# A change to a kernel

A Trainium2 kernel in raw Bass. Each change is traced through the code before it is run; then its result is given, and at the end why.

## The inputs

From the reference program:

~~~python
D_MODEL = 1024
BATCH = 1
SEQ = 128
DEPTH = 2
DEC_BATCH = 1
DEC_SEQ = 256
PAST_LEN = 128
GRID_W = 64
N_BRANCH = 4
BRANCH_W = D_MODEL // 4
POOL_GROUPS = 4
POOL_GC = BRANCH_W // POOL_GROUPS
POOL_WINDOWS = (2, 4, 8, 16)
DA_HEADS = 4
DA_HD = BRANCH_W // DA_HEADS
DA_D = DA_HD // 2
FT_GROUPS = 4
FT_GC = BRANCH_W // FT_GROUPS
MLA_HEADS = 4
MLA_NOPE = 64
MLA_ROPE = 32
MLA_V = 64
MLA_QK = MLA_NOPE + MLA_ROPE
Q_LORA = 192
KV_LORA = 128
FFN_HIDDEN = 2816
CONV_W = 3
ROPE_BASE = 10000.0
EPS = 1e-6
Q_BLOCK = 128
GATE_COLS = N_BRANCH * D_MODEL
POOL_COLS = BRANCH_W
DA_COLS = 3 * DA_HEADS * DA_HD
FT_COLS = BRANCH_W
MLA_COLS = Q_LORA + KV_LORA + MLA_ROPE
IN_COLS = GATE_COLS + POOL_COLS + DA_COLS + FT_COLS + MLA_COLS
IN_SPLITS = [GATE_COLS, GATE_COLS + POOL_COLS, GATE_COLS + POOL_COLS + DA_COLS,
             GATE_COLS + POOL_COLS + DA_COLS + FT_COLS]
kernel_name = 'hybrid_diffusion_prefix_trunk_step'
~~~

The reference program's inputs, by name, type and shape:

~~~text
x_prompt: float32 [1, 128, 1024]
x_sample: float32 [1, 256, 1024]
c: float32 [1, 1024]
c_ctx: float32 [1024]
cache_diff_k: float32 [1, 2, 128, 4, 64]
cache_diff_v: float32 [1, 2, 128, 4, 64]
cache_mla_ckv: float32 [1, 2, 128, 128]
cache_mla_krope: float32 [1, 2, 128, 32]
w_ada: float32 [2, 1024, 6144]
b_ada: float32 [2, 6144]
g_norm1: float32 [2, 1024]
g_norm2: float32 [2, 1024]
w_in: float32 [2, 1024, 5728]
pool_w: float32 [2, 4, 64, 64]
pool_scale: float32 [2, 256]
diff_qnorm: float32 [2, 32]
diff_knorm: float32 [2, 32]
diff_lambda: float32 [2, 4, 32]
diff_subln: float32 [2, 64]
mla_qa_norm: float32 [2, 192]
w_uq: float32 [2, 192, 384]
mla_kv_norm: float32 [2, 128]
w_ukv: float32 [2, 128, 512]
mla_qnorm: float32 [2, 96]
mla_knorm: float32 [2, 96]
w_branch: float32 [2, 4, 256, 1024]
w_out: float32 [2, 1024, 1024]
w_up: float32 [2, 1024, 5632]
conv_w: float32 [2, 3, 5632]
conv_b: float32 [2, 5632]
w_down: float32 [2, 2816, 1024]
~~~

## The kernel

This version passes the check below. Parts that the changes do not touch are left out, as marked.

~~~python
import math
from contextlib import ExitStack
import concourse.bass as bass
from concourse import mybir
F32 = mybir.dt.float32
F32R = mybir.dt.float32r
ACT = mybir.ActivationFunctionType
ALU = mybir.AluOpType
AX = mybir.AxisListType.X
P = 128
D = 1024
KD = D // P
DEPTH = 2
CTX, LAT, PAST = 128, 256, 128
L0 = CTX
TOK = CTX + LAT
GRID_W = 64
HEADS = 4
HD = 64
DAD = 32
QKW = 96
NOPE, ROPE, VW = 64, 32, 64
QL, KVL = 192, 128
FFN = 2816
FB = FFN // P
EPS = 1e-6
WINDOWS = (2, 4, 8, 16)
UNIT = KD * P
SLOTS = 4
U_MIX, U_GATE, U_BR, U_OUT, U_UP, U_DN = 13, 32, 8, 8, 2 * FB, 3 * KD
G0 = U_MIX
B0 = G0 + U_GATE
O0 = B0 + U_BR
P0 = O0 + U_OUT
D0 = P0 + U_UP
UNITS = D0 + U_DN
SKIP = 7
ADA = 48
HEAD = 16
START_ADA = 6
WARM = 11
CHUNK = (1, 0, 2, 3, 4, 5)
ADA_ORDER = ([(0, q, k) for q in range(6) for k in range(KD)]
# ... lines 44 to 47 left out
ADA_AT = {unit: c for c, unit in enumerate(ADA_ORDER)}
ATTN_ADA = (HEAD + KD, 72)
MIX_ADA = (7, 9, 10, 12)
NORM_ADA = (40, 88)
UP_ADA, DOWN_ADA, HOLE_ADA = 48, 56, 64
RING = [*range(16, 40), *range(48, 64), *range(72, 88)]
ADA_STEP = ([0] * 12 + [2, 0, 2, 2, 0, 2, 0, 2, 0, 2, 2, 2],) * 2
ADA_TAIL = (0, 0)
MOD_STEP = {18: 3}
STRIP = 32
PREP_GATES = 8
SCORE_BANK = (2, 3, 6, 7)
SINGLE = (16, 17)
UQ_BANK, UK_BANK = (3, 2, 6, 7), (2, 6, 7, 4)
FOURIER_BANK, POOL_BANK = (5, 2, 6), (3, 7)
STEPS = 24
MIX = ["xa0", "xa1", "q0", "q1", "k0", "k1", "xc0", "xc1", "v0", "v1", "cq", "ckv", "cqr"]
PJ = {n: i for i, n in enumerate(("xa0", "xa1", "xc0", "xc1", "q0", "q1", "k0", "k1", "cq", "ckv", "cqr"))}
SPLIT_ORDER = (0, 1, 4, 5, 2, 3, 6, 7)
SQUARES = 5
BRANCH = [(d, n) for d in range(2) for n in range(3)] + [(0, 3), (1, 3)] + [(d, n) for d in range(2, KD) for n in range(4)]
BRANCH_BANK = [(0, 1, 3, 6, 2, 4, 5)[use % 7] for use in range(len(BRANCH))]
OUT_BANK = (2, 5, 4, 0)
SUM_BANK = (4, 3)
GATED = 4
MERGED_AT = [BRANCH.index((d, 3)) + 1 for d in range(KD)]
HEAD_PARAMS = 8 + 8 + ADA
# ... lines 75 to 82 left out
PW = _n
SQUARED = ("q0", "q1", "k0", "k1", "cq", "ckv", "cqr")
CCOL = {n: (i * P, (i + 1) * P) for i, n in enumerate(("ones", "ident", "ones32", "ones64"))}
# ... lines 86 to 89 left out
CW = 11 * P
ROTATE = [j ^ 8 for j in range(32)]
TF_C = 2 * TOK
PAD = 8
PADDED = TOK + 3 * PAD
HALF_C, HALF_L = CTX // 2 + 1, LAT // 2 + 1
HALVES = HALF_C + HALF_L
TF_L = TF_C + 2 * HALF_C
TW = TF_L + 2 * 2 * HALF_L
HC = 2 * PAST + HEADS * HD + PAST + PAST
def mod_bank(layer, q):
    return (6, 0) if (layer, q) == (1, 2) else (7, 2 * P * (q % 2))
def score_bank(i, m):
    return SCORE_BANK[2 * (i % 2) + m] if i < 12 else SCORE_BANK[i % 2 if i not in SINGLE else 0]
def half(h):
    return slice(h % 2 * NOPE, h % 2 * NOPE + NOPE)
class Links:
    def __init__(self, eng, sem):
        self.eng, self.sem, self.n = eng, sem, 0
    def __call__(self, ins):
        self.n += 1
        return ins.then_inc(self.sem, 1)
    def wait(self, but=0):
        self.eng.wait_ge(self.sem, self.n - but)
def program(nc, stream, start_w, ada_w, start_ada, params, caches, consts, time_consts, x_in, cond,
            y_out, k_out, v_out, ckv_out, krope_out):
    ctx = ExitStack()
    with ctx:
        def tile(name, width, offset, dt=F32, parts=P):
            offset = -(-offset // 32) * 32
            return nc.alloc_sbuf_tensor_at(name, [parts, width], dt, offset=offset), offset + 4 * width
        def sem(name):
            return ctx.enter_context(nc.semaphore(name))
        def blocks(t, width=TOK):
            return t[:, :].rearrange("p (k t) -> p k t", t=width)
# ... lines 125 to 230 left out
        exps = wide_t[:, 4 * TOK:4 * TOK + 4 * 384].rearrange("p (a m k) -> p a m k", a=2, m=2)
        pts = (pt_t[:, :], pj_t[:, PJ["cq"] * TOK:PJ["cq"] * TOK + 3 * P])
# ... lines 233 to 237 left out
        wb = [(whi[s][:, :].rearrange("p (k m) -> p k m", m=P), wlo[s][:, :].rearrange("p (k m) -> p k m", m=P))
              for s in range(SLOTS)]
# ... lines 240 to 242 left out
        EPSC, NEGLAM, GSUB = small[:, 0:1], small[:, 1:2], small[:, 2:3]
        def pc(name, a=0, b=None, p0=0, p1=P):
            lo, hi = PCOL[name]
            return par[p0:p1, lo + a:(hi if b is None else lo + b)]
        def cc(name, p0=0, p1=P, a=0, b=None):
            lo, hi = CCOL[name]
            return cn[p0:p1, lo + a:(hi if b is None else lo + b)]
        def strip(g):
            return slice(32 * g, 32 * g + 32)
        def head_sums():
            return cn[:, CCOL["ones32"][0]:CCOL["ones32"][1]:4]
        def head_spread(g):
            return cn[strip(g), CCOL["spread"][0]:CCOL["spread"][1]]
        def row_spread(g):
            return cn[strip(g), CCOL["ident"][0] + 32 * g:CCOL["ident"][0] + 32 * g + 1].to_broadcast([32, QKW])
        bank = [ctx.enter_context(nc.psum_tensor(f"bank{i}", [P, 512], F32)) for i in range(8)]
        RANGES = ((0, CTX, 0), (L0, TOK, 1))
        TILES = (0, L0, L0 + P)
# ... lines 261 to 279 left out
        sq_ready, sq_summed, ss_done, rstd_ready, norm_full, norm_hi, norm_lo = (
            sem(n) for n in ("sq_ready", "sq_summed", "ss_done", "rstd_ready", "norm_full", "norm_hi", "norm_lo"))
# ... lines 282 to 295 left out
        scores_done, nm_ready, exp_done, probs_ready, turned, turned_out, av_done, av_out = (
            sem(n) for n in ("scores_done", "negmax_ready", "exp_done", "probs_ready", "turned", "turned_out",
                             "av_done", "av_out"))
        subsq, subss, subrs, sub_out = sem("sub_sq"), sem("sub_ss"), sem("sub_rstd"), sem("sub_out")
        br_hi, br_lo = sem("branch_hi"), sem("branch_lo")
        br_done, gated_ready, merged_ready, mrg_hi, mrg_lo = (
            sem(n) for n in ("branch_done", "gated_ready", "merged_ready", "merged_hi", "merged_lo"))
# ... lines 303 to 305 left out
        FROM = 1
# ... lines 307 to 309 left out
            def load_ada(n):
                c = RING[n]
                sp.wait_ge(ada_done, max(RING[n - 2] + 1, HEAD) if n >= 2 else HEAD)
                sp.dma_start(ada[n % 2][:, :], ada_w[c - HEAD:c - HEAD + 1, :, :].rearrange("a p n -> (a p) n")).then_inc(ada_loaded[n % 2], 16)
            def load_norm_ada(l, n):
                c = NORM_ADA[l] + n
                sp.dma_start(norm_ada[n][:, :], ada_w[c - HEAD:c - HEAD + 1, :, :].rearrange("a p n -> (a p) n")
                             ).then_inc(norm_ada_loaded[n // 4], 16)
            def load_hole_ada(n):
                c = HOLE_ADA + n
                sp.dma_start(heada[:, n], ada_w[c - HEAD:c - HEAD + 1, :, :].rearrange("a p n -> (a p) n")
                             ).then_inc(hole_ada_loaded[n // 4], 16)
# ... lines 322 to 337 left out
                def load_unit(u, i=0):
                    n = l * UNITS + i * SLOTS + u - SKIP
                    if n >= SLOTS:
                        sp.wait_ge(unit_done, FROM + SKIP + n - SLOTS + 1)
                    sp.dma_start(raw[n % SLOTS][:, :],
                                 stream[n:n + 1, :, :].rearrange("a p n -> (a p) n")
                                 ).then_inc(raw_loaded[n % SLOTS], 16)
                def load_params(c0, c1, done):
                    sp.dma_start(par[:, c0:c1], params[l:l + 1, :, c0:c1].rearrange("a p n -> (a p) n")).then_inc(done, 16)
# ... lines 347 to 416 left out
        def _(pool):
            nc.gpsimd.memset(small[:, 0:1], EPS).then_inc(eps_ready, 1)
            own = Links(pool, pool_own)
            for l in range(DEPTH):
                def sum_squares(n):
                    at = (l * 2 + n - 1) * SQUARES
                    pool.wait_ge(sq_ready, at + 2)
                    own(nc.gpsimd.tensor_tensor(wide[:, 0:2, :], wide[:, 0:2, :], wide[:, 2:4, :], ALU.add))
                    pool.wait_ge(sq_ready, at + 3)
                    own(nc.gpsimd.tensor_tensor(wide[:, 4, :], wide[:, 4, :], wide[:, 5, :], ALU.add))
                    own.wait(1)
                    own(nc.gpsimd.tensor_tensor(wide[:, 0, :], wide[:, 0, :], wide[:, 1, :], ALU.add))
                    own.wait()
                    nc.gpsimd.tensor_tensor(wide[:, 0, :], wide[:, 0, :], wide[:, 4, :], ALU.add).then_inc(sq_summed, 1)
# ... lines 431 to 483 left out
                for d in range(KD):
                    g = gated[d % GATED]
                    pool.wait_ge(gated_ready, FROM + l * KD * 4 + MERGED_AT[d])
                    if d >= 4:
                        pool.wait_ge(mrg_lo, l * KD + d - 3)
                    own(nc.gpsimd.tensor_tensor(g[:, 0:2, :], g[:, 0:2, :], g[:, 2:4, :], ALU.add))
                    own.wait()
# ... lines 491 to 493 left out
        def _(act):
            def A(out, in_, func, **kw):
                return nc.scalar.activation(out, in_, func, **kw)
            def logs():
                nc.scalar.preload_act_table_set("natural_log_exp_and_others")
            def tanhs():
                nc.scalar.preload_act_table_set("exp_and_others")
# ... lines 501 to 504 left out
            def square(k, n=2):
                A(wide[:, k:k + n, :], x[:, k:k + n, :], ACT.Square).then_inc(sq_ready, 1)
# ... lines 507 to 510 left out
            for l in range(DEPTH):
                def split(u, i=0):
                    n = l * UNITS + i * SLOTS + u - SKIP
                    s = n % SLOTS
                    act.wait_ge(raw_loaded[s], 16 * (n // SLOTS + 1))
                    if n >= SLOTS:
                        act.wait_ge(unit_done, FROM + SKIP + n - SLOTS + 1)
                    A(whi[s][:, :], raw[s][:, :], ACT.Copy).then_inc(hi_ready, 1)
                def rstds(items, after={}):
                    for i in range(len(items) + 1):
                        if i < len(items):
                            out, ss, width, ready, (semaphore, count) = items[i]
                            act.wait_ge(semaphore, count)
                            own(A(out, ss, ACT.Ln, scale=1.0 / width, bias=EPSC[0:out.shape[0]]))
                        if i >= 1:
                            out, ready = items[i - 1][0], items[i - 1][3]
                            own.wait(1 if i < len(items) else 0)
                            A(out, out, ACT.Exp, scale=-0.5).then_inc(ready, 1)
                        if i in after:
                            after[i]()
                def norm(n):
# ... lines 532 to 538 left out
                    for k in range(KD):
# ... lines 540 to 543 left out
                        for a, e, c in RANGES:
                            ins = A(ahi[:, k, a:e], wide[:, k, a:e], ACT.Identity, bias=shift[:, k, c:c + 1])
                        ins.then_inc(norm_hi, 1)
                def start_high(j):
                    act.wait_ge(start_w_loaded[j], 16)
                    A(start_hi[j][:, :], start_raw[j][:, :], ACT.Copy).then_inc(start_w_hi, 1)
                norm(0)
                if l == 0:
                    for u in range(SKIP, SKIP + 3):
                        split(u)
                for u in range(U_MIX):
# ... lines 555 to 559 left out
                    if u == U_MIX - 3:
                        rstds([(rs_t[:, 0:TOK], bank[2][:, 0:TOK], DAD, prs, (pss, l * 3 + 1))])
                    act.wait_ge(unit_done, FROM + l * UNITS + u + 1)
                    name = MIX[u]
                    if name in PJ:
                        rows = QKW if name == "cqr" else P
                        b = u if u < (3 if l else SKIP) else u % 2
                        A(pj[0:rows, PJ[name], :], bank[b][0:rows, 0:TOK], ACT.Copy).then_inc(mix_out, 1)
                    elif name == "v0":
                        A(val[:, 0:2, :], bank[u % 2][:, :].rearrange("p (t c) -> p t c", t=2), ACT.Copy).then_inc(mix_out, 1)
                    else:
                        A(val[:, 2, :], bank[u % 2][:, 0:2 * P], ACT.Copy).then_inc(mix_out, 1)
                    if name in SQUARED:
                        i, rows = SQUARED.index(name), NOPE if name == "cqr" else P
                        act.wait_ge(mix_out, l * U_MIX + u + 1)
                        A(wide[0:rows, i, :], pj[0:rows, PJ[name], :], ACT.Square).then_inc(psq, 1)
                def gate(g):
                    u = G0 + g
                    act.wait_ge(unit_done, FROM + l * UNITS + u + 1)
                    if g < PREP_GATES:
                        A(gates[g], bank[u % 2][:, 0:TOK], ACT.Copy).then_inc(gate_ready, 1)
                    else:
                        A(gates[g], bank[u % 2][:, 0:TOK], ACT.Tanh, scale=0.5).then_inc(gate_ready, 1)
# ... lines 583 to 587 left out
                for h in range(HEADS):
# ... lines 589 to 591 left out
                    act.wait_ge(uq_done, l * HEADS + h + 1)
                    A(qm[0:QKW, h, :], bank[4 + h][0:QKW, 0:TOK], ACT.Copy).then_inc(uq_out, 1)
                act.wait_ge(uq_out, (l + 1) * HEADS)
                A(wide[0:QKW, 0:4, :], qm[0:QKW, :, :], ACT.Square).then_inc(uqsq, 1)
# ... lines 596 to 598 left out
                act.wait_ge(vm_done, l * 2 + 1)
                A(vm[:, 0:2, :], bank[3][:, :].rearrange("p (t c) -> p t c", t=2), ACT.Copy).then_inc(vm_out, 1)
                act.wait_ge(uk_out, l * 5 + 1)
                act.wait_ge(kr_copied, (l + 1) * 2)
# ... lines 603 to 611 left out
                act.wait_ge(vm_done, l * 2 + 2)
                A(vm[:, 2:4, :], bank[3][:, :].rearrange("p (t c) -> p t c", t=2), ACT.Copy).then_inc(vm_out, 1)
                gate(5)
                split(G0 + 8)
                gate(6)
                split(G0 + 9)
                for t in range(3):
                    act.wait_ge(tm1_done, l * 3 + 1 + t)
                    A(fa[:, t, :], bank[FOURIER_BANK[t]][:, :], ACT.Copy).then_inc(tm1_out, 1)
                for b in range(2):
                    act.wait_ge(tm2_done, l * 4 + b + 1)
                    A(br[:, b, :], bank[POOL_BANK[b]][:, 0:TOK], ACT.Copy, scale=pc("pool_scale", b, b + 1)).then_inc(tm2_out, 1)
                gate(7)
                for b in range(2):
                    act.wait_ge(tm2_done, l * 4 + b + 3)
                    A(waves[b], bank[4 + b][:, :].rearrange("p (q c) -> p q c", q=2)[:, :, 0:HALVES], ACT.Copy).then_inc(fourier_read, 1)
                tanhs()
                def turn_out(i):
                    act.wait_ge(turned, l * STEPS + i + 1)
                    act.wait_ge(av_done, FROM + l * STEPS // 2 + i // 2)
                    n = P if (i // 4) % 3 == 0 else 3 * P
                    A(pts[i % 2][:, 0:n], bank[4][:, 0:n], ACT.Copy).then_inc(turned_out, 1)
                def split_branch(n):
                    b = SPLIT_ORDER[n]
                    A(branch_hi[b], br[:, b, :], ACT.Copy).then_inc(br_hi, 1)
                for i in range(STEPS):
                    if i >= 2:
                        turn_out(i - 2)
                    maps = 2 if i < 12 else 1
                    n = P if (i // 4) % 3 == 0 else 3 * P
                    act.wait_ge(nm_ready, l * STEPS + i + 1)
                    c = 8 + 8 * (i % 2)
                    for m in range(maps):
                        ins = A(exps[:, i % 2, m, 0:n], bank[score_bank(i, m)][:, 0:n], ACT.Exp,
# ... lines 646 to 671 left out
                turn_out(STEPS - 1)
                act.wait_ge(unit_done, FROM + l * UNITS + B0)
                act.wait_ge(av_out, FROM + (l + 1) * 6)
                split_branch(6)
                split_branch(7)
                split(B0 + 3)
                for d in range(KD + 1):
# ... lines 679 to 682 left out
                    if d >= 1:
                        act.wait_ge(merged_ready, l * KD + d)
                        A(mhi[:, d - 1, :], msum[:, (d - 1) % 4, :], ACT.Copy, scale=0.5).then_inc(mrg_hi, 1)
                for d in range(KD - 1):
                    if d in (2, 4, 6):
# ... lines 688 to 698 left out
                for i in range(FB // 2):
                    for j in range(2):
# ... lines 701 to 703 left out
                        split(u + 3, i)
                        act.wait_ge(unit_done, FROM + l * UNITS + i * SLOTS + u + 2)
                        act.wait_ge(mlp_lo, FROM + l * FB + i * 2 + j)
                        for m in range(2):
# ... lines 708 to 715 left out
                        A(ghi[:, i * 2 + j, :], f[:, 3, :],
                          ACT.Copy).then_inc(mlp_hi, 1)
                for u in range(3, U_DN + 1):
                    if u < U_DN:
# ... lines 720 to 732 left out
        def _(dve):
            V = nc.vector
# ... lines 735 to 757 left out
            for l in range(DEPTH):
                def split(u, i=0):
                    n = l * UNITS + i * SLOTS + u - SKIP
                    s = n % SLOTS
                    dve.wait_ge(hi_ready, n + 1)
                    V.tensor_tensor(wlo[s][:, :], raw[s][:, :], whi[s][:, :].bitcast(F32), ALU.subtract).then_inc(lo_ready, 1)
                def low(out, full, high):
                    return V.tensor_tensor(out, full, high.bitcast(F32), ALU.subtract)
                def modulation(at, q):
                    b, c0 = mod_bank(at, q)
                    k0, t0 = 8 * CHUNK[q], LAT if q == 4 else 0
                    dve.wait_ge(ada_done, ADA_AT[at, q, KD - 1] + 1)
                    own.wait()
                    V.transpose(rt_t[:, t0:t0 + KD * STRIP], bank[b][:, c0:c0 + KD * STRIP]).then_inc(mod_read, 1)
                    dve.wait_ge(mod_read, FROM + 6 * at + q + 1)
                    ins = V.tensor_tensor(mod[:, k0:k0 + KD, :], turned_mod[:, t0 // STRIP:t0 // STRIP + KD, 0:2],
                                          pc("b_ada", k0, k0 + KD).unsqueeze(2).to_broadcast([P, KD, 2]), ALU.add)
                    if q == 1:
                        ins.then_inc(shift_ready, 1)
                        dve.wait_ge(shift_ready, at)
                    elif q == 5:
                        ins.then_inc(gate2_ready, 1)
                    else:
                        own(ins)
                def scales(out, k0, gain):
                    own.wait()
                    own(V.scalar_tensor_tensor(out, mod[:, k0:k0 + KD, :], 1.0,
                                               pc(gain).unsqueeze(2).to_broadcast([P, KD, 2]), ALU.add, ALU.mult))
                def norm(n):
# ... lines 787 to 789 left out
                    for k in range(KD + 1):
# ... lines 791 to 797 left out
                        if k >= 1:
                            dve.wait_ge(norm_hi, (l * 2 + n) * KD + k)
                            for a, b, c in RANGES:
                                ins = V.scalar_tensor_tensor(alo[:, k - 1, a:b], wide[:, k - 1, a:b], shift[:, k - 1, c:c + 1],
                                                             ahi[:, k - 1, a:b].bitcast(F32), ALU.add, ALU.subtract)
                            ins.then_inc(norm_lo, 1)
                def start_low(j):
                    dve.wait_ge(start_w_hi, j + 1)
                    V.tensor_tensor(start_lo[j][:, :], start_raw[j][:, :], start_hi[j][:, :].bitcast(F32), ALU.subtract
                                    ).then_inc(start_w_lo, 1)
                def start_norm(j):
# ... lines 809 to 812 left out
                    if j < KD - 1:
                        turn.then_inc(start_read, 1)
                        dve.wait_ge(start_read, j + 1)
                    else:
# ... lines 817 to 845 left out
                def lambdas():
                    lam = pc("lam").rearrange("p (a b d) -> p a b d", a=2, b=2)
                    lp = lamp_t[:, :].rearrange("p (a d) -> p a d", a=2)
                    dve.wait_ge(par_loaded, 16 * l + 16)
                    own(V.tensor_tensor(lp, lam[:, :, 0, :], lam[:, :, 1, :], ALU.mult))
                    own.wait()
                    V.reduce_sum(small[:, 4:6], lp, AX).then_inc(lam_prod, 1)
                    dve.wait_ge(lam_exp, l + 1)
                    own(V.tensor_tensor(small[:, 1:2], small[:, 7:8], small[:, 6:7], ALU.subtract))
                    own.wait()
                    own(V.tensor_tensor(NEGLAM, NEGLAM, pc("lam_init"), ALU.subtract))
                    own(V.tensor_tensor(GSUB, pc("subln"), pc("one_minus_init"), ALU.mult))
# ... lines 858 to 941 left out
                def attention_out(i):
                    n, c0 = (2 if i < 12 else 6), TILES[(i // 4) % 3]
                    dve.wait_ge(av_done, FROM + (l * STEPS + i + 1) // 2)
                    V.tensor_copy(br[:, n:n + 2, c0:c0 + P],
                                  bank[5][:, 0:2 * P].rearrange("p (b t) -> p b t", b=2)).then_inc(av_out, 1)
                def low_branch(n):
                    b = SPLIT_ORDER[n]
                    dve.wait_ge(br_hi, l * 8 + n + 1)
                    low(brl[:, b, :], br[:, b, :], branch_hi[b]).then_inc(br_lo, 1)
                def maxima(i):
                    maps = 2 if i < 12 else 1
                    n = P if (i // 4) % 3 == 0 else 3 * P
                    c = 8 + 8 * (i % 2)
                    dve.wait_ge(scores_done, l * STEPS + i + 1)
                    for m in range(maps):
                        own(V.reduce_max(small[:, c + m:c + m + 1], bank[score_bank(i, m)][:, 0:n], AX))
                    own.wait()
                    V.tensor_scalar(small[:, c + 2:c + 2 + maps], small[:, c:c + maps],
                                    -(DAD if i < 12 else QKW) ** -0.5, None, ALU.mult).then_inc(nm_ready, 1)
                for i in range(STEPS):
# ... lines 962 to 974 left out
                    if i in (20, 21):
                        low_branch(i - 16)
                    dve.wait_ge(exp_done, l * STEPS + i + 1)
                    own(V.reciprocal(ri, su))
                    own.wait()
                    a0 = exps[:, i % 2, 0, 0:n]
                    if maps == 2:
                        own(V.tensor_tensor(ri[:, 1:2], ri[:, 1:2], NEGLAM, ALU.mult))
                        own(V.tensor_scalar(a0, a0, ri[:, 0:1], None, ALU.mult))
                        own.wait()
                        V.scalar_tensor_tensor(a0, exps[:, i % 2, 1, 0:n], ri[:, 1:2], a0, ALU.mult, ALU.add).then_inc(probs_ready, 1)
                    else:
                        V.tensor_scalar(a0, a0, ri[:, 0:1], None, ALU.mult).then_inc(probs_ready, 1)
# ... lines 988 to 1000 left out
                def merged_low(d):
                    dve.wait_ge(mrg_hi, l * KD + d + 1)
                    V.scalar_tensor_tensor(mlo[:, d, :], msum[:, d % 4, :], 0.5, mhi[:, d, :].bitcast(F32),
                                           ALU.mult, ALU.subtract).then_inc(mrg_lo, 1)
                for d, n in BRANCH:
                    if (d, n) == (1, 0):
# ... lines 1007 to 1011 left out
                    else:
                        dve.wait_ge(unit_done, FROM + l * UNITS + B0 + d + 1)
                    if d >= GATED:
                        dve.wait_ge(merged_ready, l * KD + d - GATED + 1)
# ... lines 1016 to 1027 left out
                def residual(d, b, gate0, done):
                    for a, e, c in RANGES:
                        ins = V.scalar_tensor_tensor(x[:, d, a:e], bank[b][:, a:e], mod[:, gate0 + d, c:c + 1], x[:, d, a:e],
                                                     ALU.mult, ALU.add)
                    ins.then_inc(done, 1)
                for d in range(KD):
                    dve.wait_ge(unit_done, FROM + l * UNITS + O0 + d + 1)
                    residual(d, OUT_BANK[d % 4], 16, x1_ready)
                    if d < KD - 1:
# ... lines 1037 to 1076 left out
                for d in range(KD):
# ... lines 1078 to 1080 left out
                    if d == KD - 1 and l < DEPTH - 1:
                        split(UNITS)
                        split(UNITS + 1)
                    dve.wait_ge(unit_done, FROM + l * UNITS + D0 + 3 * d + 3)
                    residual(d, d % 4, 40, x2_ready)
                if l < DEPTH - 1:
                    split(UNITS + 2)
        @block.tensor
        def _(pe):
            T = nc.tensor
            def modulate(w, c):
                at, q, k = ADA_ORDER[c]
                b, c0 = mod_bank(at, q)
                n = 2 * P
                for strip in range(4):
                    p0 = STRIP * strip
                    ins = T.matmul(bank[b][p0:p0 + STRIP, c0:c0 + n], conds[:, k, :], w[:, strip * n:(strip + 1) * n],
                                   start=k == 0, stop=k == KD - 1)
                ins.then_inc(ada_done, 1)
            def ring_ada(c0, c1):
                for c in range(c0, c1):
                    at, q, k = ADA_ORDER[c]
                    n = RING.index(c)
                    if k == 0 and (at, q) != (1, 2):
                        pe.wait_ge(mod_read, FROM + 6 * at + q)
                    pe.wait_ge(ada_loaded[n % 2], 16 * (n // 2 + 1))
                    modulate(ada[n % 2], c)
            def norm_units(l):
                pe.wait_ge(mod_read, FROM + 6 * l + 5)
                for n in range(KD):
                    if n % 4 == 0:
                        pe.wait_ge(norm_ada_loaded[n // 4], 64 * (l + 1))
                    modulate(norm_ada[n], NORM_ADA[l] + n)
            def hole_units():
                for n in range(KD):
                    if n % 4 == 0:
                        pe.wait_ge(hole_ada_loaded[n // 4], 64)
                    modulate(heada[:, n], HOLE_ADA + n)
            pe.wait_ge(ones_loaded, 16)
            for l in range(DEPTH):
                def unit_ready(u, i=0):
                    n = l * UNITS + i * SLOTS + u - SKIP
                    pe.wait_ge(hi_ready, n + 1)
                    pe.wait_ge(lo_ready, n + 1)
                def dense(out, u, ws, hi, lo, first=True, last=True):
                    s = (l * UNITS + u - SKIP) % SLOTS
                    n = len(ws)
                    for k, w in enumerate(ws):
                        T.matmul(out, wb[s][0][:, w, :], hi[k], start=first and k == 0, stop=False)
                        T.matmul(out, wb[s][0][:, w, :], lo[k], start=False, stop=False)
                        ins = T.matmul(out, wb[s][1][:, w, :], hi[k], start=False, stop=last and k == n - 1)
                    return ins
                HI = [ahi[:, k, :] for k in range(KD)]
                LO = [alo[:, k, :] for k in range(KD)]
                def group(u, banks, hi, lo, wait, lag=0):
                    half = KD // 2
                    outs = [bank[b][:, 0:TOK] for b in banks]
                    for k in range(KD):
                        wait(k)
                        for q in range(2):
                            if k == 0:
                                unit_ready(u + q)
                            ins = dense(outs[q], u + q, [k], hi[k:k + 1], lo[k:k + 1], k == 0, k == KD - 1)
                            if k == KD - 1:
                                ins.then_inc(unit_done, 1)
                        at = k - lag
                        if 0 <= at < half:
                            if at == 0:
                                unit_ready(u + 2)
                            dense(outs[2], u + 2, [at], hi[at:at + 1], lo[at:at + 1], at == 0, False)
                    dense(outs[2], u + 2, range(half, KD), hi[half:], lo[half:], first=False).then_inc(unit_done, 1)
                def square_sums(n):
                    out, at = bank[SUM_BANK[n]][:, 0:TOK], (l * 2 + n - 1) * SQUARES
                    pe.wait_ge(sq_summed, l * 2 + n)
                    T.matmul(out, cc("ones"), wide[:, 0, :], start=True, stop=False)
                    pe.wait_ge(sq_ready, at + SQUARES - 1)
                    T.matmul(out, cc("ones"), wide[:, KD - 2, :], start=False, stop=False)
                    pe.wait_ge(sq_ready, at + SQUARES)
                    T.matmul(out, cc("ones"), wide[:, KD - 1, :], start=False, stop=True).then_inc(ss_done, 1)
                def start_squares():
                    for _ in range(WARM):
                        T.matmul(bank[6][:, 0:P], cc("ones"), cc("ones"), start=True, stop=True)
                    for h in range(2):
                        pe.wait_ge(start_sq_sum, h + 1)
                        for k in (4 * h, 4 * h + 1):
                            ins = T.matmul(bank[4][:, 0:TOK], cc("ones"), wide[:, k, :], start=k == 0, stop=k == 5)
                    ins.then_inc(ss_done, 1)
                def start_modulate(j):
                    w = start_ada_buf[j % START_ADA]
                    pe.wait_ge(start_ada_loaded[j % START_ADA], 16 * (j // START_ADA + 1))
                    if j >= 1:
                        pe.wait_ge(start_read, j)
                    n = 2 * STRIP
                    for k in range(KD):
                        for strip in range(4):
                            p0, c = STRIP * strip, (k * 4 + strip) * n
                            ins = T.matmul(bank[7][p0:p0 + STRIP, j * n:(j + 1) * n], conds[:, k, :], w[:, c:c + n],
                                           start=k == 0, stop=k == KD - 1)
                    ins.then_inc(ada_done, 2)
                def start_products(j):
                    outs = [bank[u][:, 0:TOK] for u in range(SKIP)]
                    cols = [slice(u * P, (u + 1) * P) for u in range(SKIP)]
                    pe.wait_ge(start_w_hi, j + 1)
                    pe.wait_ge(norm_hi, j + 1)
                    for u in range(SKIP):
                        T.matmul(outs[u], start_hi[j][:, cols[u]], HI[j], start=j == 0, stop=False)
                    pe.wait_ge(start_w_lo, j + 1)
                    pe.wait_ge(norm_lo, j + 1)
                    for u in range(SKIP):
                        T.matmul(outs[u], start_hi[j][:, cols[u]], LO[j], start=False, stop=False)
# ... lines 1191 to 1193 left out
                if l == 0:
                    start_squares()
                    pe.wait_ge(cond_ready, 1)
                    start_modulate(0)
                    start_modulate(1)
                    for j in range(KD):
                        start_products(j)
                        if j + 2 < KD:
                            start_modulate(j + 2)
                else:
                    square_sums(0)
                    hole_units()
                    group(0, (0, 1, 2), HI, LO, lambda k: pe.wait_ge(norm_lo, l * 2 * KD + k + 1))
                def values(u):
                    unit_ready(u)
                    unit_ready(u + 1)
                    half = KD // 2
                    for t, c0 in enumerate(TILES):
                        if t != 1:
                            pe.wait_ge(mix_out, l * U_MIX + u - 1 + t // 2 if l or t else 1)
                        out = bank[(u + t // 2) % 2][:, (t % 2) * 2 * P:(t % 2) * 2 * P + 2 * P]
                        for k in range(KD):
                            h, lw = ahi[:, k, c0:c0 + P], alo[:, k, c0:c0 + P]
                            wh, wl = wv[(l * UNITS + u - SKIP + k // half) % SLOTS]
                            T.matmul(out, h, wh[:, k % half, :], start=k == 0, stop=False)
                            T.matmul(out, h, wl[:, k % half, :], start=False, stop=False)
                            ins = T.matmul(out, lw, wh[:, k % half, :], start=False, stop=k == KD - 1)
                            if t == 2 and k in (half - 1, KD - 1):
                                ins.then_inc(unit_done, 1)
                for u in range(3 if l else SKIP, U_MIX):
                    if MIX[u] == "v0":
                        values(u)
                    elif MIX[u] in PJ:
# ... lines 1227 to 1237 left out
                        unit_ready(u)
                        pe.wait_ge(mix_out, l * U_MIX + u - 1 if l or u > SKIP else 2)
                        dense(bank[u % 2][:, 0:TOK], u, range(KD), HI, LO).then_inc(unit_done, 1)
                    if l == 0 and MIX[u] != "v1" and u + (MIX[u] == "v0") in MIX_ADA:
                        c = HEAD + 2 * MIX_ADA.index(u + (MIX[u] == "v0"))
                        ring_ada(c, c + 2)
                def gate(g):
                    u = G0 + g
                    unit_ready(u)
                    if g < 2:
                        pe.wait_ge(mix_out, (l + 1) * U_MIX - 1 + g)
                    else:
                        pe.wait_ge(gate_ready, l * U_GATE + g - 1)
                    dense(bank[u % 2][:, 0:TOK], u, range(KD), HI, LO).then_inc(unit_done, 1)
                gate(0)
                pe.wait_ge(mod_read, FROM + 6 * l + 3)
                pe.wait_ge(psq, l * 7 + 7)
                T.matmul(bank[7][:, 0:TOK], cc("ones"), wide[:, 5, :], start=True, stop=True).then_inc(pss, 1)
                T.matmul(bank[6][:, 0:TOK], cc("ones"), wide[:, 4, :], start=True, stop=False)
                T.matmul(bank[6][:, 0:TOK], cc("ones", 0, NOPE), wide[0:NOPE, 6, :], start=False, stop=True).then_inc(pss, 1)
                gate(1)
                pe.wait_ge(prs, (l + 1) * 3)
# ... lines 1260 to 1263 left out
                for h in range(HEADS):
                    T.matmul(bank[4 + h][0:QKW, 0:TOK], pc("w_uq_b", h * QKW, (h + 1) * QKW, 0, NOPE), pj[0:NOPE, PJ["cqr"], :],
                             start=False, stop=True).then_inc(uq_done, 1)
                gate(2)
                wk = pc("w_ukv").rearrange("p (h c) -> p h c", h=HEADS)
                def latent_values(t):
                    src = ca[:, 512:512 + PAST] if t == 3 else pj[:, PJ["ckv"], TILES[t]:TILES[t] + P]
                    return T.matmul(bank[3][:, (t % 2) * 256:(t % 2) * 256 + 256].rearrange("p (h c) -> p h c", h=HEADS),
                                    src, wk[:, :, NOPE:], start=True, stop=True)
# ... lines 1273 to 1344 left out
                def pair_scores(i):
                    qt, b = (i // 4) % 3, i % 4 // 2
                    q0 = TILES[qt]
                    if i >= 1:
                        pe.wait_ge(exp_done, l * STEPS + i)
                    rows = [slice(r * DAD, (r + 1) * DAD) for r in range(4)]
                    qs = [pj[r, PJ["q0"] + b, q0:q0 + P] for r in rows]
                    for r in range(4):
                        keys = pj[rows[r], PJ["k0"] + b, 0:CTX] if qt == 0 else pj[rows[r], PJ["k0"] + b, L0:TOK]
                        ins = T.matmul(bank[SCORE_BANK[r]][:, 0:CTX if qt == 0 else LAT], qs[r], keys, start=True, stop=True)
                    if qt:
                        for r in range(4):
                            ins = T.matmul(bank[SCORE_BANK[r]][:, LAT:LAT + PAST], qs[r], ca[rows[r], b * PAST:(b + 1) * PAST],
                                           start=True, stop=True)
                    ins.then_inc(scores_done, 2)
                def scores(i):
                    qt, h = (i // 4) % 3, i % 4
                    q0 = TILES[qt]
                    q, out = qm[0:QKW, h, q0:q0 + P], bank[score_bank(i, 0)]
                    if qt == 0:
                        ins = T.matmul(out[:, 0:P], q, km[0:QKW, h, 0:CTX], start=True, stop=True)
                    else:
                        T.matmul(out[:, 0:LAT], q, km[0:QKW, h, L0:TOK], start=True, stop=True)
                        ins = T.matmul(out[:, LAT:LAT + PAST], q, kmp[0:QKW, h, :], start=True, stop=True)
                    ins.then_inc(scores_done, 1)
                def turn(i):
                    pe.wait_ge(probs_ready, l * STEPS + i + 1)
                    pe.wait_ge(turned_out, FROM + l * STEPS + i)
                    n = 1 if (i // 4) % 3 == 0 else 3
                    for k in range(n):
                        ins = T.transpose(bank[4][:, k * P:(k + 1) * P], exps[:, i % 2, 0, k * P:(k + 1) * P], cc("ident"))
                    ins.then_inc(turned, 1)
                def weigh(i):
                    qt, h0 = (i // 4) % 3, i % 4 - 1
                    pe.wait_ge(turned_out, FROM + l * STEPS + i + 1)
                    if h0 == 0:
                        pe.wait_ge(av_out, FROM + l * 6 + i // 4)
                    blocks_of = (0,) if qt == 0 else (1, 2, 3)
                    for k, t in enumerate(blocks_of):
                        for h in (h0, h0 + 1):
                            out = bank[5][(h % 2) * HD:(h % 2) * HD + HD, (h // 2) * P:(h // 2) * P + P]
                            hs = slice(h * HD, (h + 1) * HD)
                            if i >= 12:
                                v = vm[:, t, hs]
                            elif t < 3:
                                v = val[:, t, hs]
                            else:
                                v = ca[:, 256 + h * HD:256 + (h + 1) * HD]
                            ins = T.matmul(out, v, pt[h % 2][:, k, :], start=k == 0, stop=k == len(blocks_of) - 1)
                    ins.then_inc(av_done, 1)
                for i in range(STEPS):
# ... lines 1396 to 1399 left out
                    if i in SINGLE:
                        pe.wait_ge(exp_done, l * STEPS + i)
                        scores(i)
                    elif i >= 12 and i % 2 == 0:
                        pe.wait_ge(exp_done, l * STEPS + i)
                        if i == 18:
                            pe.wait_ge(subrs, (l + 1) * 2)
                        scores(i)
                        scores(i + 1)
                    elif i % 2 == 0:
                        pair_scores(i)
                    if i == 2:
                        pe.wait_ge(fourier_read, (l + 1) * 2)
                    if i >= 2:
                        turn(i - 2)
                    if i == 16:
                        pe.wait_ge(subsq, l + 1)
                        for b in range(2):
                            T.matmul(bank[(6, 3)[b]][:, 0:TOK], cc("ones64"), wide[:, b, :], start=True, stop=True).then_inc(subss, 1)
                    gate(PREP_GATES + i)
                    if i >= 3 and i % 2 == 1:
                        weigh(i - 2)
                    c = ATTN_ADA[l] + sum(ADA_STEP[l][:i])
                    ring_ada(c, c + ADA_STEP[l][i])
                c = ATTN_ADA[l] + sum(ADA_STEP[l])
                ring_ada(c, c + ADA_TAIL[l])
                turn(STEPS - 2)
                def branch(d, n):
# ... lines 1428 to 1439 left out
                    ins.then_inc(br_done if n < 3 else unit_done, 1)
                for d, n in BRANCH:
                    if n == 0:
                        unit_ready(B0 + d)
                    branch(d, n)
                    if (d, n) == (0, 0):
                        turn(STEPS - 1)
                    if (d, n) == (0, 2):
                        weigh(STEPS - 1)
                MH = [mhi[:, k, :] for k in range(KD)]
                ML = [mlo[:, k, :] for k in range(KD)]
                pe.wait_ge(gated_ready, FROM + (l + 1) * KD * 4 - 4)
                group(O0, OUT_BANK[0:3], MH, ML, lambda k: pe.wait_ge(mrg_lo, l * KD + k + 1), lag=2)
                pe.wait_ge(gated_ready, FROM + (l + 1) * KD * 4)
                for d in range(3, KD):
                    unit_ready(O0 + d)
                    if d >= SLOTS:
                        pe.wait_ge(x1_ready, FROM + l * KD + d - SLOTS + 1)
                    dense(bank[OUT_BANK[d % 4]][:, 0:TOK], O0 + d, range(KD), MH, ML).then_inc(unit_done, 1)
                square_sums(1)
                norm_units(l)
                group(P0, (0, 1, 2), HI, LO, lambda k: pe.wait_ge(norm_lo, (l * 2 + 1) * KD + k + 1))
                for j in range(3, SLOTS):
                    unit_ready(P0 + j)
                    dense(bank[j][:, 0:TOK], P0 + j, range(KD), HI, LO).then_inc(unit_done, 1)
                for i in range(U_UP // SLOTS - 1):
                    for j in range(SLOTS):
                        unit_ready(P0 + SLOTS + j, i)
                        pe.wait_ge((conv_g, conv_v)[j % 2], FROM + l * FB + i * 2 + 2 + j // 2)
                        dense(bank[j][:, 0:TOK], P0 + j, range(KD), HI, LO).then_inc(unit_done, 1)
                    if l < DEPTH - 1 and i in (1, 3, 5, 7):
                        ring_ada(UP_ADA + i - 1, UP_ADA + i + 1)
                for i in range(2):
                    for d in range(4):
# ... lines 1474 to 1486 left out
def _constants():
# ... lines 1488 to 1490 left out
    def put(name, a):
        cn[:a.shape[0], CCOL[name][0]:CCOL[name][0] + a.shape[1]] = a
# ... lines 1493 to 1500 left out
    half = 8
    inv = (np.float32(10000.0) ** (-np.arange(half, dtype=f) / f(half))).astype(f)
    t = np.arange(LAT)
    for name, fn in (("cos", np.cos), ("sin", np.sin)):
# ... lines 1505 to 1507 left out
        put(name, np.tile(np.concatenate([s * rows, rows, s * cols, cols]), (4, 1)))
# ... lines 1509 to 1523 left out
def kernel(**inputs):
# ... lines 1525 to 1529 left out
    def units(a, n):
        k = a.shape[0] // P
        return a.reshape(k, P, n, P).transpose(2, 1, 0, 3).reshape(n, P, k * P)
# ... lines 1533 to 1536 left out
    for l in range(DEPTH):
# ... lines 1538 to 1558 left out
        for c, (at, q, k) in enumerate(ADA_ORDER):
            if at == l:
                ada[c] = m[CHUNK[q], k]
        def put(name, a):
            a = np.asarray(a)
            par[l, :a.shape[0], PCOL[name][0]:PCOL[name][0] + a.shape[1]] = a
# ... lines 1565 to 1570 left out
        put("qn", np.tile(w["diff_qnorm"][l], 4)[:, None])
        put("kn", np.tile(w["diff_knorm"][l], 4)[:, None])
        put("subln", np.tile(w["diff_subln"][l], 2)[:, None])
# ... lines 1574 to 1604 left out
    outs = {"y_out": (P, KD * TOK), "k_out": (DEPTH, P, 2 * CTX), "v_out": (DEPTH, CTX, 256),
            "ckv_out": (DEPTH, KVL, CTX), "krope_out": (DEPTH, ROPE, CTX)}
    nc = bacc.Bacc("TRN2", target_bir_lowering=False, num_devices=1)
    args = {k: nc.dram_tensor(k, v.shape, F32, kind="ExternalInput").ap() for k, v in arrays.items()}
    args |= {k: nc.dram_tensor(k, v, F32, kind="ExternalOutput").ap() for k, v in outs.items()}
# ... lines 1610 to 1620 left out
~~~

## The check

Each version is built for the chip and then run in the instruction-level simulator with its race detector on. The run must end, and the outputs must be finite and agree with the reference within bounds. A version can fail by a data race, a semaphore race, a deadlock, NaN or inf, wrong values, a read of memory that it has not written, or a refusal by the build. The simulator fills memory that was never written with NaN and refuses most reads of bytes that still belong to an earlier tile.

## Change 1, to the kernel above

~~~diff
--- before.py
+++ after.py
@@ -630,7 +630,13 @@
                     act.wait_ge(turned, l * STEPS + i + 1)
                     act.wait_ge(av_done, FROM + l * STEPS // 2 + i // 2)
                     n = P if (i // 4) % 3 == 0 else 3 * P
-                    A(pts[i % 2][:, 0:n], bank[4][:, 0:n], ACT.Copy).then_inc(turned_out, 1)
+                    if i % 2 == 0:
+                        A(pts[0][:, 0:n], bank[4][:, 0:n], ACT.Copy).then_inc(turned_out, 1)
+                    elif n == P:
+                        A(pts[1][:, 0:P], bank[4][:, 3 * P:4 * P], ACT.Copy).then_inc(turned_out, 1)
+                    else:
+                        A(pts[1][:, 0:P], bank[4][:, 3 * P:4 * P], ACT.Copy)
+                        A(pts[1][:, P:3 * P], bank[5][:, 2 * P:4 * P], ACT.Copy).then_inc(turned_out, 1)
                 def split_branch(n):
                     b = SPLIT_ORDER[n]
                     A(branch_hi[b], br[:, b, :], ACT.Copy).then_inc(br_hi, 1)
@@ -1132,22 +1138,25 @@
                     return ins
                 HI = [ahi[:, k, :] for k in range(KD)]
                 LO = [alo[:, k, :] for k in range(KD)]
-                def group(u, banks, hi, lo, wait, lag=0):
+                def group(u, banks, hi, lo, wait_hi, wait_lo, lag=0):
                     half = KD // 2
                     outs = [bank[b][:, 0:TOK] for b in banks]
+                    parts = [wb[(l * UNITS + u + q - SKIP) % SLOTS] for q in range(3)]
                     for k in range(KD):
-                        wait(k)
-                        for q in range(2):
-                            if k == 0:
+                        at = k - lag
+                        now = [(q, k) for q in range(2)] + ([(2, at)] if 0 <= at < half else [])
+                        wait_hi(k)
+                        for q, c in now:
+                            if c == 0:
                                 unit_ready(u + q)
-                            ins = dense(outs[q], u + q, [k], hi[k:k + 1], lo[k:k + 1], k == 0, k == KD - 1)
-                            if k == KD - 1:
+                            T.matmul(outs[q], parts[q][0][:, c, :], hi[c], start=c == 0, stop=False)
+                        for q, c in now:
+                            T.matmul(outs[q], parts[q][1][:, c, :], hi[c], start=False, stop=False)
+                        wait_lo(k)
+                        for q, c in now:
+                            ins = T.matmul(outs[q], parts[q][0][:, c, :], lo[c], start=False, stop=q < 2 and c == KD - 1)
+                            if q < 2 and c == KD - 1:
                                 ins.then_inc(unit_done, 1)
-                        at = k - lag
-                        if 0 <= at < half:
-                            if at == 0:
-                                unit_ready(u + 2)
-                            dense(outs[2], u + 2, [at], hi[at:at + 1], lo[at:at + 1], at == 0, False)
                     dense(outs[2], u + 2, range(half, KD), hi[half:], lo[half:], first=False).then_inc(unit_done, 1)
                 def square_sums(n):
                     out, at = bank[SUM_BANK[n]][:, 0:TOK], (l * 2 + n - 1) * SQUARES
@@ -1203,7 +1212,8 @@
                 else:
                     square_sums(0)
                     hole_units()
-                    group(0, (0, 1, 2), HI, LO, lambda k: pe.wait_ge(norm_lo, l * 2 * KD + k + 1))
+                    group(0, (0, 1, 2), HI, LO, lambda k: pe.wait_ge(norm_hi, l * 2 * KD + k + 1),
+                          lambda k: pe.wait_ge(norm_lo, l * 2 * KD + k + 1))
                 def values(u):
                     unit_ready(u)
                     unit_ready(u + 1)
@@ -1369,10 +1379,12 @@
                     ins.then_inc(scores_done, 1)
                 def turn(i):
                     pe.wait_ge(probs_ready, l * STEPS + i + 1)
-                    pe.wait_ge(turned_out, FROM + l * STEPS + i)
+                    if i % 2 == 0 or i == 1:
+                        pe.wait_ge(turned_out, FROM + l * STEPS + i - i % 2)
                     n = 1 if (i // 4) % 3 == 0 else 3
                     for k in range(n):
-                        ins = T.transpose(bank[4][:, k * P:(k + 1) * P], exps[:, i % 2, 0, k * P:(k + 1) * P], cc("ident"))
+                        at = (4, k) if i % 2 == 0 else ((4, 3), (5, 2), (5, 3))[k]
+                        ins = T.transpose(bank[at[0]][:, at[1] * P:(at[1] + 1) * P], exps[:, i % 2, 0, k * P:(k + 1) * P], cc("ident"))
                     ins.then_inc(turned, 1)
                 def weigh(i):
                     qt, h0 = (i // 4) % 3, i % 4 - 1
@@ -1410,8 +1422,9 @@
                         pair_scores(i)
                     if i == 2:
                         pe.wait_ge(fourier_read, (l + 1) * 2)
-                    if i >= 2:
+                    if i >= 2 and i % 2 == 0:
                         turn(i - 2)
+                        turn(i - 1)
                     if i == 16:
                         pe.wait_ge(subsq, l + 1)
                         for b in range(2):
@@ -1449,7 +1462,8 @@
                 MH = [mhi[:, k, :] for k in range(KD)]
                 ML = [mlo[:, k, :] for k in range(KD)]
                 pe.wait_ge(gated_ready, FROM + (l + 1) * KD * 4 - 4)
-                group(O0, OUT_BANK[0:3], MH, ML, lambda k: pe.wait_ge(mrg_lo, l * KD + k + 1), lag=2)
+                group(O0, OUT_BANK[0:3], MH, ML, lambda k: pe.wait_ge(mrg_hi, l * KD + k + 1),
+                      lambda k: pe.wait_ge(mrg_lo, l * KD + k + 1), lag=2)
                 pe.wait_ge(gated_ready, FROM + (l + 1) * KD * 4)
                 for d in range(3, KD):
                     unit_ready(O0 + d)
@@ -1458,7 +1472,8 @@
                     dense(bank[OUT_BANK[d % 4]][:, 0:TOK], O0 + d, range(KD), MH, ML).then_inc(unit_done, 1)
                 square_sums(1)
                 norm_units(l)
-                group(P0, (0, 1, 2), HI, LO, lambda k: pe.wait_ge(norm_lo, (l * 2 + 1) * KD + k + 1))
+                group(P0, (0, 1, 2), HI, LO, lambda k: pe.wait_ge(norm_hi, (l * 2 + 1) * KD + k + 1),
+                      lambda k: pe.wait_ge(norm_lo, (l * 2 + 1) * KD + k + 1))
                 for j in range(3, SLOTS):
                     unit_ready(P0 + j)
                     dense(bank[j][:, 0:TOK], P0 + j, range(KD), HI, LO).then_inc(unit_done, 1)
~~~

### Trace

1. The hunks in order.
- `turn_out` (ScalarE): even i still copies `bank[4][:, 0:n]` into `pts[0]`. Odd i copies `bank[4][:, 384:512]`, and for n = 384 also `bank[5][:, 256:512]`, into `pts[1]`. `turned_out` is incremented on the last copy only.
- `group` (TensorE): the single `wait` splits into `wait_hi` and `wait_lo`. The three products per chunk are reordered, and `parts` picks the weight slots. It touches `unit_done`, `hi_ready`, `lo_ready`.
- The three callers add waits on `norm_hi` (twice) and `mrg_hi` (once).
- `turn`: the `turned_out` wait is kept for even i and for i = 1. Odd i transposes into (bank 4, block 3), (bank 5, block 2), (bank 5, block 3).
- The TensorE attention loop issues `turn(i - 2)` and `turn(i - 1)` at even i and no turn at odd i.

2. `group`, operands and flags. `dense` uses slot `(l * UNITS + u - SKIP) % SLOTS` for unit u+q, and `parts[q]` is the same expression. UNITS = 13+32+8+8+44+24 = 129; for l = 1, u = 0 the slots are 122%4 = 2, 3, 0. Each chunk still receives whi·hi, wlo·hi and whi·lo. `start=c == 0` falls on the first matmul of each output, and the three outputs sit in different banks. With lag = 2, q = 2 runs chunks 0 to 3 at k = 2 to 5, and the closing `dense(..., first=False)` adds chunks 4 to 7. `unit_done` still rises three times, in the order q = 0, 1, 2.

3. `group`, waits. Is `hi[c]` read early? ScalarE ends `norm` chunk k with `ins.then_inc(norm_hi, 1)`, and VectorE waits `norm_hi >= (l * 2 + n) * KD + k` for chunk k-1. Chunk k therefore completes at (2l+n)·8+k+1: 16+k+1 for l = 1, n = 0, matching `l * 2 * KD + k + 1`. `merged_low(d)` waits `mrg_hi >= l * KD + d + 1` for `mhi[:, d]`, the same count as the new caller. The `lo` operands follow `wait_lo(k)` with c ≤ k.
The output banks are now first written after `wait_hi(0)` rather than after the low wait. For O0, `pe.wait_ge(gated_ready, ... - 4)` stands before the group unchanged. Whether any bank release leaned on the low semaphore depends on `norm` and `branch`, which are partly left out.

4. Coverage of turns. The loop issues pairs (0,1) at i = 2 through (20,21) at i = 22. `turn(STEPS - 2)` and `turn(STEPS - 1)` follow after the loop as before. `turned` still counts in the order of i, and `turn_out` reads the blocks that `turn` wrote. The layout of `pts[1]` is block 0 at 0:128 and blocks 1, 2 at 128:384, which matches `pt[h % 2][:, k, :]`.

5. Is there a cycle from issuing `turn(i - 1)` one step earlier? At i = 2, l = 0, TensorE issues `pair_scores(2)`, which needs `exp_done >= 2`, then `turn(0)`, then `turn(1)`. `turn(1)` needs `probs_ready >= 2`. VectorE raises that after `exp_done >= 2`, already met. ScalarE at step 2 runs `turn_out(0)`, needing `turned >= 1` and `av_done >= FROM + 0`. At step 3 `turn_out(1)` needs `turned >= 2` and the same `av_done`. At i = 4, `turn(2)` needs `turned_out >= 3` (FROM plus two copies), given at ScalarE step 3. `weigh(1)` at TensorE step 3 needs the same value. Lines 962 to 974 and 646 to 671 are left out; the printed waits form no cycle.

6. The `turned_out` waits by number, l = 0, FROM = 1. `turn_out(j)` brings the count to 1+j+1.
- `turn(0)` waits for 1, the base value.
- `turn(1)` waits for 1+0+1-1 = 1, also the base value. The old code waited for 2, which meant `turn_out(0)` had finished.
- `turn(2)` waits for 3: `turn_out(0)` and `turn_out(1)` are done.
- `turn(3)` has no wait. The old code waited for 4, which meant `turn_out(2)` had finished.
So no odd turn is ordered after the copy of the preceding even step.

7. Do TensorE and ScalarE meet in bank 4? `turn(0)` writes `bank[4][:, 0:128]` and increments `turned` to 1. That releases `act.wait_ge(turned, l * STEPS + i + 1)`, and ScalarE reads `bank[4][:, 0:128]` on all 128 partitions. TensorE's next instruction is `turn(1)`, writing `bank[4][:, 384:512]` on all 128 partitions after waits on `probs_ready >= 2` and `turned_out >= 1` only. Neither derives from `turn_out(0)`: `probs_ready` for step 1 follows `exp_done >= 2`, and that Exp precedes `turn_out(0)` in ScalarE's program. In the other direction, `turn_out(0)` waits for `turned >= 1`, not 2.
The columns are disjoint, but the bank and all four quadrants are the same. The Trainium skill, "PSUM — Partial Sum Buffer", states that two engines on one bank and quadrant at once collide even on disjoint columns, and that guarding is by bank and quadrant, not by address. The pair is unordered in the first layer at i = 2, and again for every pair (2,3) through (20,21).

8. Bank 5. From i = 5 on (n = 384), odd turns write `bank[5][:, 256:512]`. VectorE's `attention_out` reads `bank[5][:, 0:256]` after `av_done`. `weigh(3)` is issued at TensorE step 5 and releases that read; `turn(5)` at step 6 has no wait on `av_out`. The printed lines give no order there. ScalarE's `turn_out(5)` read of bank 5 and VectorE's read share the bank as well, and the same page counts two readers as a collision. The call site of `attention_out` is left out, so this pair is likely rather than certain.

9. Same-byte reuse. Does `turn(3)` overwrite `bank[4][:, 384:512]` before `turn_out(1)` has read it? `turn(2)` stands in front of it on TensorE's queue and waits `turned_out >= 3`, which closes it. For the two-copy case the increment sits on the second copy; the same page gives ScalarE a strict FIFO queue. Each `weigh` group opens with `start=k == 0` and closes inside one call, so a transpose clearing bank 5's written-bits never lands inside an open group. The `fourier_read` wait at i = 2 still precedes both first turns, covering the earlier contents of banks 4 and 5.

10. Weighing. The `group` rewrite closes on counts, flags and slots. Values and deadlock checks close on the printed lines. The fault met first is the unordered pair in bank 4 at i = 2 of layer 0: TensorE's `turn(1)` write against ScalarE's `turn_out(0)` read, present on every schedule because no semaphore links them. The bank 5 pairs come later. The forecast is a data race reported as a PSUM bank conflict.

Verdict before the run: it fails with a data race (chance of passing: 5 in 100).

### Result

The version failed with a data race.

~~~text
PsumBankConflict: PSUM bank conflict (core 0): Activation READ(bank4) and the earlier PE WRITE(bank4) both use PSUM bank 4, partitions 0-31, and nothing orders them: the earlier instruction is PE instruction #957 and engine Activation is only synchronized with PE instructions through #956.
Prior Instruction I-6851 :  PE Matmult wait:S[turned_out]>=1 out=[dt.float32@bank4_set+384:[[512, 128], [1, 128]]] in=[dt.float32@consts_68_set+128:[[1408, 128], [1, 128]], dt.float32@wide_70_set+2304:[[3072, 128], [1, 128]]] start_tensor_calc=True stop_tensor_calc=True is_transpose=True tile_size=(128, 128) tile_position=(0, 0)  update:S[turned]++1
Current Instruction I-1265 : ACT Activation wait:S[av_done]>=1 out=[dt.float32@probs_t_94_set:[[384, 128], [1, 128]]] in=[dt.float32@bank4_set:[[512, 128], [1, 128]], 0, 1, 0] func=ActivationFunctionType.Copy  update:S[turned_out]++1
~~~

## Trying a fix

Step 7 found this fault: `turn(1)` is PE instruction #957, I-6851, released at `turned_out` >= 1 and writing from column 384 of bank 4. I-1265 is `turn_out(0)`, synchronized only through #956. The thinned wait in `turn` is at fault. Step 8's bank 5 pair is mended there too.

~~~diff
--- before.py
+++ after.py
@@ -1380,7 +1380,8 @@
                 def turn(i):
                     pe.wait_ge(probs_ready, l * STEPS + i + 1)
-                    if i % 2 == 0 or i == 1:
-                        pe.wait_ge(turned_out, FROM + l * STEPS + i - i % 2)
+                    pe.wait_ge(turned_out, FROM + l * STEPS + i)
                     n = 1 if (i // 4) % 3 == 0 else 3
+                    if i % 2 and n == 3:
+                        pe.wait_ge(av_out, FROM + l * 6 + i // 4)
                     for k in range(n):
                         at = (4, k) if i % 2 == 0 else ((4, 3), (5, 2), (5, 3))[k]
~~~

`turn(1)` now waits for 2, so `turn_out(0)` has left bank 4, and every later turn follows all earlier copies. The `av_out` wait puts `turn(5)` after `attention_out(3)`, and with it the ScalarE copy. `turn_out(i - 2)` opens its step, so the first wait closes no printed cycle. The risk is the left-out call of `attention_out`: placed after the Exp of step 7 it would deadlock, since that Exp follows `turn_out(5)`. An earlier place is likely. Chance of passing: 77 in 100.

The patched version passed the check.

The run confirms that the pair in bank 4 is now ordered and that the paired turns finish in the simulator; the patched version was not run on a chip. The restored wait cures the fault. It gives up the overlap of an odd turn with the preceding even copy, so the spare block in bank 4 no longer buys independence. The `av_out` wait was not tested alone; its need rests on the left-out call of `attention_out`.

## Why change 1 failed

The deciding rule goes by bank and quadrant, not by column. The Trainium skill, "PSUM — Partial Sum Buffer", states that two engines on one bank and quadrant at once collide even on disjoint columns. A chip would be harmed whenever the two overlap: status 1004 and mostly wrong read data. Before the change, `pe.wait_ge(turned_out, FROM + l * STEPS + i)` protected bank 4, since each turn waited for all earlier copies.

The trace in hindsight. Step 7 decided it, built on the counts of step 6. One detail of step 8 is false: odd turns do not write bank 5 at every i from 5 on, since i = 13 and 15 have n = 128 and use bank 4 alone; it does not bear on the result. Step 3 left the bank release in `group` open on left-out lines of `norm` and `branch`; the patched version keeps the rewritten `group`, and its pass settles that for the simulator only. Step 5 rested partly on left-out lines; the patched version keeps the paired turns and ran to its end, with more waits than step 5 counted. Step 8's bank 5 pairs rested on the unprinted call site of `attention_out`; the patched version orders them by `av_out`, and no run showed whether they raced without it.

To carry over. When a change moves a TensorE output into spare columns of a PSUM bank and weakens a wait on that ground, list every ScalarE or VectorE access to the same bank and quadrant and find a semaphore that orders each pair; disjoint columns do not separate them.
